# A change to a kernel

A Trainium2 kernel in raw Bass. Each change is traced through the code before it is run; then its result is given, and at the end why.

## The inputs

From the reference program:

~~~python
D_MODEL = 1024
BATCH = 1
SEQ = 256
DEPTH = 2
GRID_W = 64
CTX_LEN = 256
D_MIX = 1024
HEAD_DIM = 64
EPS = 1e-6
A_GROUPS = 4
A_WIDTH = A_GROUPS * HEAD_DIM
CHUNK = 128
B_HEADS = 8
B_KV_HEADS = 2
B_GROUP = B_HEADS // B_KV_HEADS
B_WIDTH = B_HEADS * HEAD_DIM
B_KV_WIDTH = B_KV_HEADS * HEAD_DIM
Q_BLOCK = 128
ATTN_SCALE = HEAD_DIM ** -0.5
ROPE_THETA = 10000.0
HALF_ROT = HEAD_DIM // 2
ROPE_FREQS = HALF_ROT // 2
C_HEADS = 4
C_WIDTH = C_HEADS * HEAD_DIM
M_CHUNK = 128
F_BIAS_LO = 3.0
F_BIAS_HI = 6.0
SPLIT_SIZES = (A_WIDTH, A_WIDTH, A_WIDTH,
               B_WIDTH, B_KV_WIDTH, B_KV_WIDTH, B_WIDTH,
               C_WIDTH, C_WIDTH, C_WIDTH, C_WIDTH, C_WIDTH, 4 * C_HEADS)
D_IN = 3 * A_WIDTH + 2 * B_WIDTH + 2 * B_KV_WIDTH + 5 * C_WIDTH + 4 * C_HEADS
N_MIXERS = 2
N_A_LAYERS = (DEPTH + 1) // 2
N_B_LAYERS = DEPTH // 2
ATTN_SCALE_2 = HEAD_DIM ** -0.5
A_DILATED = ((128, 1), (512, 4), (2048, 16))
A_N_GROUPS = 3
B_HEADS_2 = D_MODEL // HEAD_DIM
def setup_inputs(seed=0):
    out = dict(first_inputs(seed))
    for name, value in second_inputs(seed + 1).items():
        if name != "x":
            out[name + "_2"] = value
    return out
def setup_inputs(seed=0):
    import zlib
    import numpy as np
    out = dict(_drawn_inputs(seed))
    spreads = {}
    factors = {'b_ada': 4.506,
     'g_norm': 5.502,
     'b_s': 8.0,
     'g_q': 8.0,
     'g_k': 8.0,
     'g_head': 8.0,
     'norm_mix_2': 8.0,
     'norm_ffn_2': 4.813,
     'rel_bias_2': 4.696,
     'a_q_norm_2': 8.0,
     'a_k_norm_2': 8.0,
     'b_f_bias_2': 8.0,
     'b_q_norm_2': 8.0,
     'b_k_norm_2': 8.0,
     'router_group_b_2': 7.751,
     'router_expert_b_2': 8.0}
    for name, (base, spread) in spreads.items():
        noise = np.random.default_rng([zlib.crc32(name.encode()), seed]).standard_normal(out[name].shape)
        drawn = base * np.exp(spread * noise) if base else spread * noise
        out[name] = __import__('jax').numpy.asarray(drawn.astype(out[name].dtype))
    for name, factor in factors.items():
        out[name] = (out[name] * factor).astype(out[name].dtype)
    return out
~~~

## The kernel

This version passes the check below. Parts that the changes do not touch are left out, as marked.

~~~python
from contextlib import ExitStack
import numpy as np
import concourse.bass as bass
from concourse import mybir
F32 = mybir.dt.float32
F32R = mybir.dt.float32r
ALU = mybir.AluOpType
ACT = mybir.ActivationFunctionType
AX = mybir.AxisListType
D = 1024
KB = D // 128
T = 4
# ... lines 13 to 19 left out
D_IN = 3344
# ... lines 21 to 43 left out
MODS_DURING = ((0, 1, 2), (10, 11))
GROUPS = ([(2, 4, 0), (2, 4, 1), (0, 2, 0), (0, 2, 1)], [(2, 4, 0), (2, 4, 1)])
UNITS_BLOCK1 = 20
def max_steps(group):
    t0, blocks, _ = group
# ... lines 49 to 60 left out
        for kind, layer, c in MODS_BEHIND[0].get(n, ()):
# ... lines 62 to 68 left out
    for n, (lo, hi) in enumerate(CHUNKS):
        chunk("win", 1, lo, hi)
        for kind, layer, c in MODS_BEHIND[1].get(n, ()):
# ... lines 72 to 94 left out
def build(nc, A, out):
    es = ExitStack()
    with es:
# ... lines 98 to 101 left out
        X = sb("X", T * D).rearrange("p (t d) -> p t d", t=T)
# ... lines 103 to 106 left out
        Pf = sb("P", T * D_IN)
        P = Pf.rearrange("p (t d) -> p t d", t=T)
# ... lines 109 to 115 left out
        acc = sb("acc", 4 * 512).rearrange("p (a s n) -> p a s n", a=2, s=2)
# ... lines 117 to 127 left out
        K = sb("K", NK)
        VA, VB, VD = sb("VA", NVA), sb("VB", 48), sb("VD", 96)
        vrows = Qf[:, 4000:4384]
        silu_c = sb("silu_c", 40)
# ... lines 132 to 149 left out
        PTf = sb("PT", 2 * 768)
        PT = PTf.rearrange("p (a n) -> p a n", a=2)
# ... lines 152 to 155 left out
        WB = [split(f"WB_{i}", 2048, at).rearrange("p (c s n) -> p c s n", c=2, s=2)
              for i, at in enumerate((gr_at, pt_at + 4 * 1024))]
# ... lines 158 to 162 left out
        ps = es.enter_context(nc.psum_tensor("ps", [128, 4096], F32))[:, :]
        hankel = nc.dram_tensor("hankel", [2, 3, 48, HANKEL], F32).ap()
        def bank(b, lo=0, hi=512):
            return ps[:, b * 512 + lo:b * 512 + hi]
        ident = K[:, K_ID:K_ID + 128]
        ones = K[:, K_ONE:K_ONE + 128]
# ... lines 169 to 172 left out
        def sm(cols):
            pos[0] += cols
            assert pos[0] <= 1000, pos
# ... lines 176 to 193 left out
        def S(name):
            if name not in sem:
                sem[name] = es.enter_context(nc.semaphore(name))
            return sem[name]
        full = [S(f"slot_full_{i}") for i in range(RING)]
        hk_hi = [S(f"hk_hi_{i}") for i in range(6)]
        hk_lo = [S(f"hk_lo_{i}") for i in range(4)]
        items = ring_items()
        for name in ("const_in", "rows_in", "rows_late", "x_in", "oh_in", "chain_dve", "chain_act", "pe_freed", "dve_freed",
# ... lines 203 to 209 stand in the diff
                     "groups", "perm_T", "perm_T_sb", "px", "px_act", "px_dve", "lf_abs", "lf_ln", "lf", "cums", "cums_sb", "x_tile", "gained", "moe_y", "yg", "y_rows", "logits_T", "logits_sb",
                     "args_exp", "vw", "kv", "states", "qk", "z", "z_T", "z_T_sb", "from_state", "inter", "num", "num_used"):
            S(name)
# ... lines 213 to 215 left out
            def up(self, name, k=1):
                self.n[name] = self.n.get(name, 0) + k
                return self.n[name]
            def at(self, name):
                return self.n.get(name, 0)
# ... lines 221 to 224 left out
        for n, it in enumerate(flat):
# ... lines 226 to 231 left out
        for n, it in enumerate(flat):
            per_slot[n % RING] += 2 if it[0] == "moe" and it[3] < 2 else 1
            fills.append(per_slot[n % RING])
        def dma_item(sp, n):
# ... lines 236 to 240 left out
            else:
                kind, layer, lo, hi, half = it
                w = A[{"ada": "w_ada", "ada2": "w_ada_2", "win": "w_in", "wout": "w_out", "awin": "a_w_in_2",
# ... lines 244 to 249 left out
        for n, it in enumerate(flat):
            kind = it[0]
            if kind == "ada":
# ... lines 253 to 255 left out
            if kind == "ada2":
# ... lines 257 to 275 left out
            elif kind in ("wout", "awout", "bwout"):
# ... lines 277 to 281 left out
                released.append(("outp", outs + tiles - 1 if it[2] == 0 else outs))
# ... lines 283 to 295 left out
        def ada_copy_at(a):
            return acc[:, a % 2, a // 2 % 2, :]
# ... lines 298 to 306 left out
        GI = Pf[:, 13092:13096].bitcast(mybir.dt.int32)
# ... lines 308 to 312 left out
        def _(sp):
# ... lines 314 to 326 left out
            def late_rows():
# ... lines 328 to 336 left out
                for a, name in enumerate(("a_q_norm_2", "a_k_norm_2", "b_q_norm_2", "b_k_norm_2")):
# ... lines 338 to 342 left out
            while n < len(flat):
# ... lines 344 to 362 left out
                if part < 2:
                    d4 = slot(n).rearrange("p (k w n) -> p k w n", k=4, w=2)
                    for w, name in enumerate(("w_gate_2", "w_up_2")):
# ... lines 366 to 372 left out
            for t in LAT:
                sp.wait_ge(S("x_tile"), X_MOE[1] - 3 + t)
                sp.dma_start(out[0, (t - 2) * 128:(t - 1) * 128, :], X[:, t, :]).then_inc(S("out_done"), 16)
# ... lines 376 to 382 stand in the diff
        O = X[:, 0:2, :].rearrange("p t (k n) -> p (t k) n", n=256)
        NCUM = split("NCUM", 384, q_at + 4 * 4608)
        CUM = Qf[:, 4992:5024].rearrange("p (t h) -> p t h", t=2)
        R = Pf[:, 12288:13056]
        GT = Pf[:, 13056:13088]
# ... lines 388 to 390 left out
        XR = Pf[:, 4096:6144].rearrange("p (k n) -> p k n", k=KB)
# ... lines 392 to 396 left out
        def mixer_units(ch):
            first = "awin" if ch < 18 else "bwin"
            at = [m for m, it in enumerate(flat) if it[0] == first][0]
            return units_at[at] + 2 * (ch if ch < 18 else ch - 18)
        def block_weights(kind, l, chunks, k, n):
            lo = chunks[n][1]
            it = index[(kind, l, lo, lo + 512, k // 4)]
            return slot(it)[:, 512 * (k % 4):512 * (k % 4) + 512], it
        rounded = split("rounded", 400, p_at + 4 * 12672)
        def win_block(q):
# ... lines 407 to 409 left out
            cols = slice((k % 4) * w, (k % 4) * w + w)
# ... lines 411 to 413 left out
        jrev = rounded[:, 0:128]
        ident_r, causal, both = rounded[:, 0:128], [rounded[:, 128:256], rounded[:, 256:384]], rounded[:, 384:400]
        PB = [Ef[:, 0:1024], PTf[:, 0:1024]]
# ... lines 417 to 429 stand in the diff
            return [(g, t, a) for g, group in enumerate(GROUPS[l]) for t, a in max_steps(group)]
        def dilated_chunks(half):
            out_ = []
# ... lines 433 to 450 stand in the diff
                cols = 256 if g == 0 else 128
                src = bass.AP(tensor=base.tensor, offset=base.offset, ap=[[1, 128], [HANKEL, 2], [1, cols]])
# ... lines 453 to 459 stand in the diff
                table(1, v, HBL[:, v], hk_lo[v])
            for v in range(24):
                pool.wait_ge(S("scores"), UNITS_BLOCK1 + v + 1)
# ... lines 463 to 467 left out
            nc.gpsimd.tensor_copy(ident_r, ident).then_inc(S("rounded"), 1)
            nc.gpsimd.tensor_copy(rounded[:, 128:384], K[:, K_MU:K_MU + 256]).then_inc(S("rounded"), 1)
            nc.gpsimd.tensor_copy(both, K[:, K_H:K_H + 16]).then_inc(S("rounded"), 1)
        def act_block2(act, c, link, norm, transposed_rows, evict, from_dve, rstd_small, exponentials, row_sums, row_logs, gate_rows_out, s_):
            def split_x(n, half):
                act.wait_ge(S("xt_act"), 4 * n + 2 * half - 2)
                act.wait_ge(S("xt_dve"), 4 * n + 2 * half - 2)
                ks = slice(4 * half, 4 * half + 4)
                s_.activation(YP[:, 0, ks], XR[:, ks], ACT.Copy).then_inc(S("y_hi"), 1)
            def high_of(item_kind, chunks, first, n, k):
                if n == len(chunks):
                    return
                q = 8 * (first + n) + k
                w, it = block_weights(item_kind, 0, chunks, k, n)
# ... lines 482 to 487 left out
            def entrance(item_kind, chunks, first, x):
                for half in range(2):
                    split_x(x, half)
                    for k in (2 * half, 2 * half + 1):
                        high_of(item_kind, chunks, first, 0, k)
            def qkv(item_kind, chunks, first, gain, beside=None):
                def high(n, k):
                    high_of(item_kind, chunks, first, n, k)
                def transposed(dst, col):
                    for t in range(2):
                        act.wait_ge(S("p2a"), c.up("p2a"))
                        s_.activation(dst[:, :, 128 * t:128 * t + 128],
                                      bank(4 + t).rearrange("p (a n) -> p a n", a=4), ACT.Identity,
                                      scale=G2[:, col:col + 1]).then_inc(S("a2p"), 1)
                def out(kind, dst, t):
                    if kind == "v":
                        evict(dst[:, t, :], lambda b: b)
                    else:
                        u = c.up("evict") - 1
                        act.wait_ge(S("proj"), u + 1)
                        s_.activation(PTf[:, 512 * t:512 * t + 512], bank(u % 4), ACT.Copy)
                        s_.activation(Ef[:, 512 * t:512 * t + 512], bank(u % 4), ACT.Square).then_inc(S("evict"), 1)
                act.wait_ge(S("pv"), c.at("units"))
                before = None
                for n, (kind, _, dst) in enumerate(chunks):
# ... lines 513 to 516 left out
                    if before is not None:
# ... lines 518 to 526 left out
                assert before is None
            def dilated_attention(half):
                c.up("row_max", 12)
                for u in range(12):
                    cols = 384 if u % 3 == 0 else 256
                    s_.activation(PB2[:, u % 2, :, 0:cols], exponentials(u, cols), ACT.Exp).then_inc(S("probs"), 1)
                    if half == 0 and u >= 8:
                        high_of("awin", dilated_chunks(1), 9, 0, u - 8)
            def forget_attention():
                for p in range(8):
                    row_sums(p, 8, NM2, RS2, [(i, lo, hi, 16 * i + 2 * p + t) for i in range(2)
                                              for t, (lo, hi) in enumerate(((0, 128), (128, 384)))])
                row_logs(RS2)
                for p in range(8):
                    x = exponentials(p, 384)
                    for i in range(2):
                        for b, cols in enumerate((slice(0, 256), slice(256, 384))):
# ... lines 544 to 603 left out
            act.wait_ge(S("pv"), c.at("units"))
# ... lines 605 to 607 left out
            def log_sigmoid():
                act.wait_ge(S("lf_abs"), 1)
                link(s_.activation(BB[:, 0:32], BB[:, 0:32], ACT.Exp, scale=-1.0))
                s_.activation(BB[:, 0:32], BB[:, 0:32], ACT.Ln, bias=ones[:, 0:1]).then_inc(S("lf_ln"), 1)
# ... lines 612 to 615 left out
        def dve_block2(dve, c, invert_rstd, link, to, tt, ts, from_act, from_pe, ada_ops, ada_cols, pending, mods, norm, row_max, split_max, columns_of, out_proj, v):
# ... lines 617 to 654 left out
                        ops = ada_ops("ada2", 1, mod[n // 3])
# ... lines 656 to 681 left out
            def moe(i):
# ... lines 683 to 751 left out
                def sorted_tokens(half):
# ... lines 753 to 757 left out
                    ks = slice(4 * half, 4 * half + 4)
# ... lines 759 to 767 left out
                link(v.reciprocal(e1, e1))
# ... lines 769 to 780 left out
                def gated(place, n):
                    cols = slice(512 * n, 512 * n + 512)
                    tt(YG[:, place, cols], bank(4 + 2 * place + n), GR[:, 0, cols], ALU.mult).then_inc(S("yg"), 1)
                for x, (s, e) in enumerate(EXPERTS):
                    us = [(t, 2 * (x % 2) + t, unit_moe(i, x, t)) for t in PLACES[s]]
                    for t, u, n in us:
                        dve.wait_ge(S("moe_exp"), n)
                        h_, col = Ef[:, 256 * u:256 * u + 256], 16 * t + 4 * s + e
                        link(v.scalar_tensor_tensor(h_, h_, 1.0, bank(u, 0, 256), ALU.add, ALU.mult))
                        v.scalar_tensor_tensor(h_, h_, GT[:, col:col + 1], bank(u, 256, 512), ALU.mult, ALU.mult
# ... lines 791 to 794 left out
                    for t, u, n in us:
                        dve.wait_ge(S("moe_hT"), n)
                        h_ = slice(256 * u, 256 * u + 256)
# ... lines 798 to 801 left out
                    if x == N_EXP - 2:
                        dve.wait_ge(S("gate_rows_sb"), c.up("gate_rows_sb"))
# ... lines 804 to 827 left out
                    row_max([nm], row_banks(u, 4), lambda y: [y[:, :, 0:256].rearrange("p i (t n) -> p i t n", t=2)])
            def dilated_shift(p, at):
                dve.wait_ge(S("max_T"), c.up("max_T"))
                v.tensor_reduce(SHIFT3[:, p % 2], bank(at)[0:33, :].rearrange("p (x q) -> p q x", x=2), AX.X, ALU.min
# ... lines 832 to 846 stand in the diff
                def maxima(p):
                    nm = DILATED_MAX[p % 2]
                    to("max_rows", tt(nm[3], nm[1], nm[2], ALU.min))
# ... lines 850 to 852 left out
                dilated_row_step(3)
                dilated_shift(0, 4)
                ada_cols()
# ... lines 856 to 865 stand in the diff
                    if g == 0 and p > 0:
                        finals(4 * half + p - 1, bank(4 + (p - 1) % 2))
                    if half == 0 and u >= 8:
                        low_of("awin", dilated_chunks(1), 9, 0, u - 8)
                    c.up("pv")
                    next(ops, None)
# ... lines 872 to 878 stand in the diff
                    row_step(p, 8, nm[:, p])
                dve.wait_ge(S("row_log"), c.up("row_log"))
                link(tt(NM2, NM2, RS2, ALU.subtract))
# ... lines 882 to 884 left out
                def shift_of(p):
# ... lines 886 to 888 left out
                    tt(SHIFT2[:, p % 2].rearrange("p (c q) -> p c q", c=3), rows(bank(6, 0, 128), 3), bc(K[:, at:at + 3], 128), ALU.mult
                       ).then_inc(S("shift_rows"), 1)
                def out_of(p):
                    dve.wait_ge(S("pv"), c.at("pv"))
                    to("o_used", v.tensor_copy(O[:, p, :], bank(4 + p % 2, 0, 256)))
                shift_of(0)
                for p in range(8):
# ... lines 896 to 899 left out
                    c.up("pv")
# ... lines 901 to 906 left out
            mods("ada2", 1)
# ... lines 908 to 930 left out
        def pe_block2(pe, c, mm, tp, ada, norm_by_tile, unit, project, from_dve, head, max_rows_transposed, row_bank, gate_rows, out_proj, gate_sets):
            gate_sets[0] = 1
            def passes(dst, x, w, start, stop_):
                for n, (a, b) in enumerate(((0, 0), (0, 1), (1, 0))):
                    ins = mm(dst, x(a), w(b), start=(start and n == 0), stop=(stop_ and n == 2))
                return ins
            def qkv(item_kind, chunks, first, x, mod=False, beside={}):
                before = None
                tokens = [[YP[:, :, :, 128 * t:128 * t + 128] for t in range(2)] for _ in chunks]
# ... lines 940 to 942 left out
                for n in range(len(chunks)):
                    us = [c.up("proj") - 1 for _ in range(2)]
                    pe.wait_ge(S("evict"), us[1] - 3)
                    for k in range(8):
# ... lines 947 to 960 left out
                        if k == 5 and before in ("q", "k"):
                            pe.wait_ge(S("o_used"), c.at("o_used"))
# ... lines 963 to 978 left out
            def moe(i):
# ... lines 980 to 1002 left out
                for k in range(KB):
                    if k == 4:
                        pe.wait_ge(S("gate_rows_sb"), 3 + 2 * i + 2)
# ... lines 1006 to 1085 left out
            def row_scores(q, k, idx, n, ahead, more, sums=False):
                b = row_bank(n, ahead, sums)
                for lo, hi, t in ((0, 128, 0), (128, 384, 1)):
                    for i in range(2):
                        mm(bank(b + i, lo, hi), q[head(i), idx, 128 * t:128 * t + 128], k[head(i), idx, 0:hi - lo],
                           start=(t == 0), stop=False)
                more(b).then_inc(S("row_scores"), 1)
            def transposed_scores(q, k, idx, u, p, more):
                for lo, hi, kb in ((0, 256, 0), (256, 384, 1)):
                    for i in range(2):
                        mm(bank(2 * (u % 2) + i, lo, hi), k[head(i), idx, 128 * kb:128 * kb + 128],
                           q[head(i), idx, 128 * kb:256], start=(kb == 0), stop=False)
                more(2 * (u % 2))
                for i in range(2):
                    ins = mm(bank(2 * (u % 2) + i, 0, 384), ones_r[head(i), :], SHIFT2[head(i), p % 2], start=False, stop=True)
                ins.then_inc(S("scores"), 1)
            def dilated_attention(half):
                def rows_of(u):
# ... lines 1104 to 1106 left out
                    if g > 0:
                        b = row_bank(u, 4)
                        for t in range(2):
                            for i in range(2):
                                at = slice(128 * t, 128 * t + 128)
                                mm(bank(b + i)[:, at], DQT[head(i), 4 * g + p, at], DKT[head(i), 4 * g + p, at],
# ... lines 1113 to 1125 left out
                def scores_of(u):
# ... lines 1127 to 1130 left out
                    blocks = ((0, 256, 0, 0), (256, 384, 1, 128)) if g == 0 else ((0, 128, 0, 0), (128, 256, 1, 128))
                    for lo_, hi_, kb, at in blocks:
                        for i in range(2):
                            mm(bank(b + i, lo_, hi_), DKT[head(i), 4 * g + p, 128 * kb:128 * kb + 128],
                               DQT[head(i), 4 * g + p, at:at + hi_ - lo_], start=(kb == 0), stop=False)
# ... lines 1136 to 1143 left out
                    for i in range(2):
# ... lines 1145 to 1148 left out
                        else:
                            ins = mm(bank(b + i, 0, 256).rearrange("p (a n) -> p a n", a=2), one, even_odd(m),
                                     start=False, stop=True)
                    ins.then_inc(S("scores"), 1)
                def values_of(u):
                    p, g = u // 3, u % 3
# ... lines 1155 to 1176 stand in the diff
                                 (3, lambda t: even_odd(bank(at, 256, 512)[0:33, :])[:, t])):
                        for t in range(2):
                            col = 2 * n + t
                            ins = tp(o(t), DM[p % 2][:, col:col + 33])
                    ins.then_inc(S("max_T"), 1)
                for u in range(4):
                    rows_of(u)
                maxima_transposed(0, 4)
                ada(1, bank(5, 0, 8))
                for u in range(12):
                    p, g = u // 3, u % 3
                    if g == 0:
                        pe.wait_ge(S("shift_rows"), c.up("shift_rows"))
                    if u >= 2:
                        pe.wait_ge(S("probs"), probs0 + u - 1)
                    scores_of(u)
# ... lines 1193 to 1208 stand in the diff
                def rows_of(p):
                    def bias(b):
                        for i in range(2):
                            hot = both[:, 2 * p + i:2 * p + i + 1].to_broadcast([128, 128])
# ... lines 1213 to 1223 left out
                def values_of(p):
                    pe.wait_ge(S("probs"), probs0 + p + 1)
                    if p >= 2:
                        pe.wait_ge(S("o_used"), used0 + p - 1)
                    o = bank(4 + p % 2)
                    for kb, (lo, hi) in enumerate(((0, 256), (256, 384))):
                        for i in range(2):
                            at = 128 * (2 * (p % 4) + i) + 64
                            ins = mm(o[head(i), 128 * kb:256], FV[:, kb, p // 4, at:at + 64], PB2[:, p % 2, i, lo:hi],
                                     start=(kb == 0), stop=(kb == 1))
                    ins.then_inc(S("pv"), 1)
                probs0 = c.up("probs", 8) - 8
                used0 = c.up("o_used", 8) - 8
                pe.wait_ge(S("rounded"), 5)
# ... lines 1238 to 1240 left out
                for p in range(8):
                    pe.wait_ge(S("shift_rows"), c.up("shift_rows"))
# ... lines 1243 to 1248 left out
                pe.wait_ge(S("o_used"), used0 + 8)
# ... lines 1250 to 1267 left out
            def sums_of_log_sigmoid():
# ... lines 1269 to 1271 left out
                mm(bank(6, 256, 384)[0:16, :], LF[:, 0:16], ones, start=True, stop=False)
                mm(bank(6, 256, 384)[0:16, :], LF[:, 16:32], tri[0], start=False, stop=True)
                mm(bank(6, 384, 400), tri[0], LF[:, 0:16], start=True, stop=True)
                mm(bank(6, 400, 416), ones, LF[:, 0:16], start=True, stop=False)
# ... lines 1276 to 1285 left out
        XS = Pf[:, 0:T * D].rearrange("p (t d) -> p t d", t=T)
        KD = PTf[:, 0:1024].rearrange("p (t a n) -> p t a n", t=T, a=2)
# ... lines 1288 to 1302 left out
        def _(pool):
# ... lines 1304 to 1307 left out
            nc.gpsimd.tensor_copy(ones_r, ones).then_inc(S("rounded"), 1)
            pool.wait_ge(S("hk_sb"), 1)
            pool.dma_start(hankel.rearrange("a g c j -> c (a g) j"),
                           Qf[0:48, 0:6 * HANKEL].rearrange("c (g j) -> c g j", g=6)).then_inc(S("hk_out"), 16)
            pool.wait_ge(S("hk_out"), 16)
# ... lines 1313 to 1347 left out
        def _(act):
            c = Count()
            s_ = nc.scalar
            def link(ins):
                ins.then_inc(S("chain_act"), 1)
                act.wait_ge(S("chain_act"), c.up("chain_act"))
# ... lines 1354 to 1372 left out
            act.dma_start(Pf[0:33, 5000:5000 + 3 * HANKEL], A["bucket_onehot"]).then_inc(S("oh_in"), 16)
# ... lines 1374 to 1378 left out
            s_.activation(silu_c[:, 0:24], VA[:, 0:24], ACT.Tanh, scale=0.5).then_inc(S("silu_e"), 1)
# ... lines 1380 to 1430 left out
            def first_layer_rows(scale, shift):
# ... lines 1432 to 1438 left out
                act.wait_ge(S("hk_out"), 16)
# ... lines 1440 to 1466 left out
            def post(l, ci, L):
                if ci == 0:
                    from_dve()
                    link(s_.activation(BB[:, 0:32], BB[:, 0:32], ACT.Exp, scale=-1.0))
                    s_.activation(BB[:, 0:32], BB[:, 0:32], ACT.Ln, bias=ones[:, 0:1]).then_inc(S("a2d"), 1)
# ... lines 1472 to 1482 left out
            def exponentials(u, cols):
                n = c.up("units") - 1
                act.wait_ge(S("scores"), n + 1)
                if u >= 2:
                    act.wait_ge(S("pv"), n - 1)
# ... lines 1488 to 1499 left out
            def attention_block1(l, logs):
# ... lines 1501 to 1503 left out
                def sums(n):
# ... lines 1505 to 1524 left out
            def block1(l):
# ... lines 1526 to 1532 left out
                for k, (lo, hi) in enumerate(CHUNKS):
# ... lines 1534 to 1547 left out
                for half, w in enumerate((CQ, CV)):
# ... lines 1549 to 1560 left out
                for kb in (0, 1, 6, 7):
                    evict(XT[:, kb, L[0] * 128:512], lambda b: b[:, L[0] * 128:512])
            def gate_rows_out(n):
                for s in range(n):
                    act.wait_ge(S("gate_rows"), c.up("gate_rows"))
                    s_.activation(GR[:, s, :], ps[:, 2048 + 1024 * s:3072 + 1024 * s], ACT.Copy
                                  ).then_inc(S("gate_rows_sb"), 1)
# ... lines 1568 to 1572 left out
        def _(dve):
            c = Count()
            v = nc.vector
            def link(ins):
                ins.then_inc(S("chain_dve"), 1)
                dve.wait_ge(S("chain_dve"), c.up("chain_dve"))
            def to(name, ins):
                ins.then_inc(S(name), 1)
                dve.wait_ge(S(name), c.up(name))
            def tt(out_, a, b, op):
                return v.tensor_tensor(out_, a, b, op)
            def ts(out_, a, s1, s2=None, op0=ALU.mult, op1=ALU.add):
                return v.tensor_scalar(out_, a, s1, s2, op0, op1) if s2 is not None else \
# ... lines 1586 to 1595 left out
            link(v.memset(silu_c, 0.0))
# ... lines 1597 to 1600 left out
            to("vec_cols", v.tensor_copy(VD, bank(6, 128, 224)))
            dve.wait_ge(S("silu_e"), 1)
            link(ts(silu_c[:, 0:24], silu_c[:, 0:24], 0.5, 0.5))
# ... lines 1604 to 1611 stand in the diff
                    w = slot(n).rearrange("p (k n) -> p k n", k=4)
# ... lines 1613 to 1619 stand in the diff
                                ins = v.scalar_tensor_tensor(o, w[:, kk, :], sc, o, ALU.mult, ALU.add)
                            if (kk, s) != (3, len(sides) - 1):
                                link(ins)
# ... lines 1623 to 1625 left out
            def ada(kind, l, ch):
                for _ in ada_ops(kind, l, ch):
                    pass
                ada_cols()
                a = c.up("ada") - 1
                pending.append((kind, l, ch, a, bank(6 + a % 2, 0, 8)))
            def ada_cols():
                if pending:
                    kind, l, ch, a, b = pending.pop()
                    dve.wait_ge(S("ada_cols"), a + 1)
                    src = b.rearrange("p (s j) -> p s j", s=2)
                    if kind == "ada":
# ... lines 1638 to 1646 left out
            def ada_sums(flushes, chunks):
                dve.wait_ge(S("ada_cols0"), flushes)
                for l, ch in chunks:
# ... lines 1650 to 1652 left out
            def mods(kind, l):
                ada_cols()
                if kind == "ada":
# ... lines 1656 to 1660 left out
                else:
                    for s, (at, col) in enumerate(((VNM, 8), (VNF, 32))):
                        ins = v.scalar_tensor_tensor(A2[:, l, s, :], M2[:, l, col:col + 8], 1.0,
# ... lines 1664 to 1667 left out
            def invert_rstd(tiles):
                r_ = rstd[:, tiles[0]:tiles[-1] + 1]
                from_act()
                to("d2a", v.reciprocal(r_, r_))
# ... lines 1672 to 1674 left out
            def transposed_block(k, tiles, scale, shift, dst=None):
                dve.wait_ge(S("xs_T"), c.up("xs_T", 2))
                for s in ((0, 1) if len(tiles) == 4 else (0,)):
                    lo, hi = (256, 512) if s == 0 else (0, 256)
                    ins = v.tensor_scalar(XT[:, k, lo:hi] if dst is None else dst[:, k, :], bank(k, lo, hi), scale(s)[:, k:k + 1],
# ... lines 1680 to 1810 left out
            def columns_of(kind, l, ch, b):
                pending.append((kind, l, ch, c.up("ada") - 1, b))
                ada_cols()
            def attention_block1(l, gate_exponents):
                groups, chunks, steps = GROUPS[l], MODS_DURING[l], row_steps(l)
                ops = (op for ch in chunks for op in ada_ops("ada2", 0, ch))
# ... lines 1817 to 1829 left out
                def shift(g):
                    at = K_D1 + 4 * (g % 2)
                    tt(SHIFT1[g % 2].rearrange("p (c q) -> p c q", c=4), rows(bank(5, 0, 128), 4), bc(K[:, at:at + 4], 128), ALU.mult
                       ).then_inc(S("shift_rows"), 1)
                def finals(g):
                    t0, _, kv = groups[g]
                    dve.wait_ge(S("pv"), c.at("pv"))
                    to("o_used", v.tensor_copy(P[:, t0:t0 + 2, BQ + 256 * kv:BQ + 256 * kv + 256],
                                               bank(4).rearrange("p (t n) -> p t n", t=2)))
# ... lines 1839 to 1872 left out
            def out_proj(tiles, side, behind=None):
                dve.wait_ge(S("gate_rows_sb"), c.up("gate_rows_sb", len(set(side(t) for t in tiles))))
                for t in tiles:
                    for n in range(2):
                        u = c.up("outp") - 1
                        dve.wait_ge(S("outp"), u + 1)
# ... lines 1879 to 2020 left out
            def mlstm(l):
# ... lines 2022 to 2027 left out
                def scaled_state(n):
# ... lines 2029 to 2033 left out
                    e = PTf[:, 260 * (n % 2):260 * (n % 2) + 260].rearrange("p (a r n) -> p r a n", a=2, r=2)
                    to("inter", tt(e, by_half(n, 65), bc(inter[:, 4 * q:4 * q + 4].rearrange("p (a r) -> p r a", a=2), 65),
                                   ALU.mult))
                def normalized(n):
# ... lines 2038 to 2040 left out
                    e = PTf[:, 260 * (n % 2):260 * (n % 2) + 260].rearrange("p (h n) -> p h n", h=4)
# ... lines 2042 to 2046 left out
                    link(v.reciprocal(dn, dn))
# ... lines 2048 to 2064 left out
            for g in range(3):
                dve.wait_ge(S("hk_ps"), g + 1)
# ... lines 2067 to 2071 left out
            to("hk_sb", ins)
# ... lines 2073 to 2077 left out
            mods("ada", 0)
            block1(0)
            block1(1)
            dve_block2(dve, c, invert_rstd, link, to, tt, ts, from_act, from_pe, ada_ops, ada_cols, pending, mods, norm, row_max, split_max, columns_of, out_proj, v)
        @block.tensor
        def _(pe):
# ... lines 2084 to 2093 left out
            pe.wait_ge(S("vec_cols"), 1)
            def ada(sides, to=None):
                a, n = c.up("ada") - 1, c.up("ada_dve")
                pe.wait_ge(S("dve_freed"), 2 * n)
# ... lines 2098 to 2104 stand in the diff
                a = ada_index(l, ch)
                for half in range(2):
                    n = index[("ada", l, 512 * ch, 512 * ch + 512, half)]
                    item_ready(pe, n)
                    w = slot(n).rearrange("p (k n) -> p k n", k=4)
                    for k in range(4):
                        ins = mm(ada_rows_at(a)[32 * k:32 * k + 32, :], silu_c[:, 4 * half + k:4 * half + k + 32], w[:, k, :],
                                 start=(half == 0), stop=(half == 1))
                    ins.then_inc(S("ada_used"), 1)
            def ada_row_cols(chunks):
# ... lines 2115 to 2117 left out
                for l, ch in chunks:
# ... lines 2119 to 2124 left out
            def norm(tiles, blocks=range(KB)):
                for k in blocks:
# ... lines 2127 to 2136 left out
            def norm_by_tile(tiles):
                complete = c.up("x_tile", len(tiles))
                def transposes(t, blocks):
                    for k in blocks:
# ... lines 2141 to 2158 left out
            def project(b, t, its, lo, hi, width, kk=4, lhs=lambda kb, t: XT[:, kb, 128 * t:128 * t + 128], blocks=range(KB)):
                for half, n in enumerate(its):
                    item_ready(pe, n)
                    w = slot(n)[:, 0:kk * width].rearrange("p (k n) -> p k n", k=kk)
                    for k in range(kk):
                        if half * kk + k not in blocks:
# ... lines 2165 to 2168 left out
            def project_split(n):
                w = CHUNKS[n][1] - CHUNKS[n][0]
                us = [c.up("proj") - 1 for _ in range(T)]
                for k in range(KB):
# ... lines 2173 to 2177 left out
                    for t in range(T):
                        if k == 0 and us[t] >= 4:
                            pe.wait_ge(S("evict"), us[t] - 3)
                        b, cols = bank(us[t] % 4, 0, w), slice(128 * t, 128 * t + 128)
# ... lines 2182 to 2190 left out
            def head(i):
                return slice(64 * i, 64 * i + 64)
# ... lines 2193 to 2205 left out
            def attention_block1(l):
                groups, chunks = GROUPS[l], MODS_DURING[l]
                units = [(g, kb) for g, (_, blocks, _) in enumerate(groups) for kb in range(blocks)]
                steps = row_steps(l)
                def step(n):
                    g, t, a = steps[n]
                    t0, blocks, kv = groups[g]
# ... lines 2213 to 2219 left out
                def transposed_scores(u):
                    g, kb = units[u]
# ... lines 2222 to 2229 left out
                def values(u):
                    g, kb = units[u]
                    _, blocks, kv = groups[g]
                    pe.wait_ge(S("probs"), probs0 + u + 1)
                    if kb == 0 and g > 0:
                        pe.wait_ge(S("o_used"), c.up("o_used"))
# ... lines 2236 to 2238 left out
                    ins.then_inc(S("pv"), 1)
                pe.wait_ge(S("rounded"), 1)
# ... lines 2241 to 2244 left out
                for u, (g, kb) in enumerate(units):
                    if kb == 0:
                        pe.wait_ge(S("shift_rows"), c.up("shift_rows"))
# ... lines 2248 to 2259 left out
                pe.wait_ge(S("o_used"), c.up("o_used"))
                for _ in chunks[1 if len(steps) > 8 else 0:]:
                    ada(1)
            def gate_rows(cols):
                for s, col in enumerate(cols):
# ... lines 2265 to 2267 left out
                    ins.then_inc(S("gate_rows"), 1)
            def out_proj(kind, l, tiles, lhs, last_blocks=None):
                pe.wait_ge(S("evict"), c.at("proj"))
                for t in tiles:
                    for n in range(2):
# ... lines 2273 to 2284 left out
                        ins.then_inc(S("outp"), 1)
# ... lines 2286 to 2341 left out
            def block1(l):
# ... lines 2343 to 2369 left out
                mm(bank(7, 32, 64), ones, LF, start=True, stop=True).then_inc(S("p2d"), 1)
# ... lines 2371 to 2424 left out
            for g in range(3):
                mm(bank(g, 0, HANKEL)[0:48, :], RELB[0:33, :], Pf[0:33, 5000 + g * HANKEL:5000 + (g + 1) * HANKEL],
                   start=True, stop=True).then_inc(S("hk_ps"), 1)
# ... lines 2428 to 2431 left out
            pe.wait_ge(S("hk_sb"), 1)
# ... lines 2433 to 2451 left out
        for half, at in ((0, s // 64), (1, s % 64)):
# ... lines 2453 to 2497 left out
~~~

## The check

Each version is built for the chip and then run in the instruction-level simulator with its race detector on. The run must end, and the outputs must be finite and agree with the reference within bounds. A version can fail by a data race, a semaphore race, a deadlock, NaN or inf, wrong values, a read of memory that it has not written, or a refusal by the build. The simulator fills memory that was never written with NaN and refuses most reads of bytes that still belong to an earlier tile.

## Change 1, to the kernel above

~~~diff
--- before.py
+++ after.py
@@ -203,7 +203,7 @@
                      "vec_T", "vec_cols", "silu_e", "silu_done", "ada_sums", "ada_cols", "mods_done",
                      "sq_sum", "xs", "xs_T", "xt_act", "xt_dve", "proj", "evict", "a2d", "d2a", "p2d", "d2p",
                      "p2a", "a2p", "row_scores", "row_max", "row_sum", "row_log", "max_rows", "max_T", "shift_rows", "scores", "probs",
-                     "pv", "o_used", "ones_in", "rounded", "gate_rows", "gate_rows_sb", "yT", "yT_act", "yT_dve", "outp", "hk_ps", "hk_sb", "hk_out", "hk_in",
+                     "pv", "o_used", "rounded", "gate_rows", "gate_rows_sb", "yT", "yT_act", "yT_dve", "outp", "hk_ps", "hk_sb", "hk_out", "hk_in",
                      "moe_gu", "moe_exp", "moe_hid", "moe_T", "moe_hT", "w_hi", "w_lo", "w_used", "h_lo", "x_hi", "x_lo",
                      "out_done", "chain_pool", "gf_in", "rel_in", "moe_dve", "vec_in", "ada_used", "ada_rows_sb", "ada_sums_done", "ada_cols0", "x_in_0", "x_in_1", "x_in_2", "x_in_3",
                      "bz_tanh", "bz_silu", "zm_exp", "b_hi", "b_lo", "b_used", "y_hi", "y_lo", "gains", "xt_hi", "xt_lo", "win_lo", "win_used",
@@ -376,7 +376,7 @@
             sp.wait_ge(S("out_done"), 32)
         DQT = Pf[:, 0:3072].rearrange("p (a n) -> p a n", a=12)
         DKT = Pf[:, 3072:6144].rearrange("p (a n) -> p a n", a=12)
-        DV = Pf[:, 6144:12672].rearrange("p (t g n) -> p t g n", t=2, g=3)
+        DV = Pf[:, 6144:9216].rearrange("p (t g n) -> p t g n", t=2, g=3)
         FQT = Pf[:, 0:2048].rearrange("p (a n) -> p a n", a=8)
         FKT = Pf[:, 3072:5120].rearrange("p (a n) -> p a n", a=8)
         FV = Pf[:, 6144:10496].rearrange("p (t g n) -> p t g n", t=2, g=2)
@@ -417,13 +417,11 @@
         SHIFT1 = [split(f"SHIFT1_{n}", 512, p_at + 4 * (2 * n * D_IN + AV)) for n in range(2)]
         PB2 = Ef.rearrange("p (u i n) -> p u i n", u=2, i=2)
         SHIFT2 = split("SHIFT2", 768, pt_at).rearrange("p (u n) -> p u n", u=2)
-        RINV2 = acc[:, 0, 1, 0:256]
+        RINV2 = PTf[:, 768:1024]
         SHIFT3 = SHIFT2.rearrange("p u n -> p (u n)")[0:33, 0:512].rearrange("p (u n) -> p u n", u=2)
         DILATED_MAX = [[z.rearrange("p (i n) -> p i n", i=2)[:, :, 2 * n:2 * n + 2] for n in range(4)] for z in DM]
         def even_odd(ap):
             return ap.rearrange("p (n a) -> p a n", a=2)
-        def values_and_ones(chain, h, i):
-            return chain[:, 128 * h:128 * h + 128] if i else chain[:, 128 * h + 64:128 * h + 192]
         def row_banks(n, ahead):
             return (0, 2, 4, 6)[n % 4] if n < ahead else 6
         def row_steps(l):
@@ -433,18 +431,13 @@
             for g in range(3):
                 lo = g * 3072 + half * 512
                 out_ += [("q", lo, DQT[:, 4 * g:4 * g + 4, :]), ("k", lo + 1024, DKT[:, 4 * g:4 * g + 4, :]),
-                         ("v", lo + 2048, DV[:, :, g, 64:1088].rearrange("p t (h n) -> p t h n", h=8)[:, :, :, 0:64])]
+                         ("v", lo + 2048, DV[:, :, g])]
             return out_
         def forget_chunks():
             return [(kind, 1024 * a + 512 * h, (FQT[:, 4 * h:4 * h + 4, :], FKT[:, 4 * h:4 * h + 4, :],
                                                  FV[:, :, h, 64:1088].rearrange("p t (h n) -> p t h n", h=8)[:, :, :, 0:64])[a])
                     for a, kind in enumerate("qkv") for h in range(2)]
         def pool_block2(pool):
-            def ones_between(region, blocks):
-                chain = region.rearrange("p (b n) -> p b n", b=blocks)
-                nc.gpsimd.memset(chain[:, :, 0:1024].rearrange("p b (h n) -> p b h n", h=8)[:, :, :, 0:64], 1.0
-                                 ).then_inc(S("ones_in"), 1)
-                nc.gpsimd.memset(chain[:, :, 1024:1088], 1.0).then_inc(S("ones_in"), 1)
             def table(part, v, dst, sem_):
                 pair, g = v // 3, v % 3
                 base = hankel[part, g, 16 * g + 2 * pair:16 * g + 2 * pair + 2, :]
@@ -453,7 +446,6 @@
                 pool.dma_start(dst[:, :, 0:cols], src.bitcast(F32R)).then_inc(sem_, 16)
             pool.wait_ge(S("x_tile"), X_BLOCK1)
             nc.gpsimd.tensor_copy(jrev, K[:, K_J:K_J + 128]).then_inc(S("rounded"), 1)
-            ones_between(Pf[:, 6144:12672], 6)
             for v in range(6):
                 table(0, v, HBH[:, v], hk_hi[v])
             for v in range(4):
@@ -832,15 +824,8 @@
                                 ).then_inc(S("shift_rows"), 1)
             def finals(p, b):
                 dve.wait_ge(S("pv"), c.at("pv"))
-                for i in range(2):
-                    o, s = slice(64 * i, 64 * i + 64), slice(64 - 64 * i, 128 - 64 * i)
-                    link(v.reciprocal(RINV2[o, :], b[s, 256 * i:256 * i + 256]))
-                for i in range(2):
-                    o = slice(64 * i, 64 * i + 64)
-                    ins = tt(O[o, p, :], b[o, 256 * i:256 * i + 256], RINV2[o, :], ALU.mult)
-                    if i == 0:
-                        link(ins)
-                to("o_used", ins)
+                link(v.reciprocal(RINV2, b[:, 256:512]))
+                to("o_used", tt(O[:, p, :], b[:, 0:256], RINV2, ALU.mult))
             def dilated_attention(half):
                 chunks = range(6 * half + 3, 6 * half + 6)
                 ops = (op for ch in chunks for op in ada_ops("ada2", 1, ch))
@@ -856,10 +841,8 @@
                 for u in range(12):
                     p, g = u // 3, u % 3
                     if g == 2 and p < 3:
-                        if p > 0:
-                            columns_of("ada2", 1, chunks[p - 1], bank(5 - p % 2, 0, 8))
                         maxima(p + 1)
-                        dilated_shift(p + 1, 6)
+                        dilated_shift(p + 1, 5 - p % 2)
                     if u + 4 < 12:
                         dilated_row_step(u + 4)
                     next(ops, None)
@@ -872,7 +855,9 @@
                 finals(4 * half + 3, bank(5))
                 for _ in ops:
                     pass
-                columns_of("ada2", 1, chunks[2], bank(6, 0, 8))
+                dve.wait_ge(S("ada_cols"), c.at("ada") + 3)
+                for n, ch in enumerate(chunks):
+                    columns_of("ada2", 1, ch, bank(6, 8 * n, 8 * n + 8))
             def forget_attention():
                 nm = NM2.rearrange("p (i q t) -> p q i t", i=2, t=2)
                 for p in range(8):
@@ -1155,22 +1140,23 @@
                     pe.wait_ge(S("probs"), probs0 + u + 1)
                     if g == 0 and p >= 2:
                         pe.wait_ge(S("o_used"), used0 + p - 1)
-                    b = bank(4 + p % 2)
-                    for i, h in enumerate((2 * p, 2 * p + 1)):
-                        o = b[:, 256 * i:256 * i + 256]
-                        for kb in range(2):
-                            weights = values_and_ones(DV[:, kb, g], h, i)
-                            if g == 0:
-                                lo, hi = ((0, 256), (256, 384))[kb]
-                                ins = mm(o[:, 128 * kb:256], weights, PB2[:, u % 2, i, lo:hi], start=(i == 0 and kb == 0), stop=False)
-                            else:
-                                ins = mm(even_odd(o)[:, kb], weights, PB2[:, u % 2, i, 128 * kb:128 * kb + 128],
-                                         start=False, stop=(g == 2 and i == 1 and kb == 1))
+                    o, sums = bank(4 + p % 2, 0, 256), bank(4 + p % 2, 256, 512)
+                    for kb in range(2):
+                        for to in (o, sums):
+                            for i in range(2):
+                                at = 64 * (2 * p + i)
+                                weights = DV[:, kb, g, at:at + 64] if to is o else ones[:, 0:64]
+                                if g == 0:
+                                    lo, hi = ((0, 256), (256, 384))[kb]
+                                    ins = mm(to[head(i), 128 * kb:256], weights, PB2[:, u % 2, i, lo:hi],
+                                             start=(kb == 0 and to is o), stop=False)
+                                else:
+                                    ins = mm(even_odd(to[head(i), :])[:, kb], weights, PB2[:, u % 2, i, 128 * kb:128 * kb + 128],
+                                             start=False, stop=(g == 2 and kb == 1 and to is sums))
                     ins.then_inc(S("pv"), 1)
                 probs0 = c.up("probs", 12) - 12
                 used0 = c.up("o_used", 4) - 4
                 pe.wait_ge(S("rounded"), 2)
-                pe.wait_ge(S("ones_in"), 2)
                 def maxima_transposed(p, at):
                     pe.wait_ge(S("max_rows"), c.up("max_rows"))
                     for n, o in ((0, lambda t: bank(at, 128 * t, 128 * t + 128)[0:33, :]),
@@ -1193,16 +1179,14 @@
                     if g == 2 and p < 3:
                         if p > 0:
                             pe.wait_ge(S("o_used"), used0 + p)
-                            ada(1, bank(5 - p % 2, 0, 8))
-                        maxima_transposed(p + 1, 6)
+                        maxima_transposed(p + 1, 5 - p % 2)
                     if u > 0:
                         values_of(u - 1)
-                    if g == 2 and p < 3:
-                        pe.wait_ge(S("shift_rows"), c.at("shift_rows") + 1)
                     if u + 4 < 12:
                         rows_of(u + 4)
                 values_of(11)
-                ada(1, bank(6, 0, 8))
+                for n in range(3):
+                    ada(1, bank(6, 8 * n, 8 * n + 8))
                 if half == 1:
                     pe.wait_ge(S("o_used"), used0 + 4)
             def forget_attention():
@@ -1604,8 +1588,9 @@
             to("silu_done", tt(silu_c[:, 0:24], silu_c[:, 0:24], VA[:, 0:24], ALU.mult))
             pending = []
             def ada_ops(kind, l, ch):
-                b_ = c.up("ada_dve") % 2
-                sides = ((0, 0), (1, 8)) if kind == "ada" else ((0, 16),)
+                a_ = c.up("ada_dve")
+                assert kind == "ada2"
+                sides = ((0, 16),)
                 for half in range(2):
                     n = index[(kind, l, ch * 512, ch * 512 + 512, half)]
                     item_ready(dve, n)
@@ -1613,7 +1598,7 @@
                     for kk in range(4):
                         k = half * 4 + kk
                         for s, col in sides:
-                            o, sc = acc[:, b_, s, :], silu_c[:, col + k:col + k + 1]
+                            o, sc = acc[:, a_ % 2, a_ // 2 % 2, :], silu_c[:, col + k:col + k + 1]
                             if k == 0:
                                 ins = v.tensor_scalar(o, w[:, kk, :], sc, None, ALU.mult)
                             else:
@@ -2098,7 +2083,7 @@
                 to = bank(6 + a % 2, 0, 8) if to is None else to
                 for s in range(sides):
                     for j in range(4):
-                        ins = mm(to[:, 4 * s + j:4 * s + j + 1], acc[:, n % 2, s, 128 * j:128 * j + 128],
+                        ins = mm(to[:, 4 * s + j:4 * s + j + 1], acc[:, n % 2, n // 2 % 2, 128 * j:128 * j + 128],
                                  ones[:, 0:1], start=True, stop=True)
                 ins.then_inc(S("ada_cols"), 1)
             def ada_rows(l, ch):
~~~

### Trace

1. Hunks in order.
 - Name list: `ones_in` goes.
 - `DV`: `Pf[:, 6144:12672]` becomes `6144:9216`, so n = 512.
 - `RINV2`: `acc[:, 0, 1, 0:256]` becomes `PTf[:, 768:1024]`; `values_and_ones` goes.
 - v chunks: destination `DV[:, :, g]`.
 - Pool: `ones_between` and its call go.
 - `finals`: one reciprocal of columns 256:512, one multiply.
 - DVE `dilated_attention`: maxima banks `5 - p % 2` instead of 6; three `columns_of` at the end in bank 6.
 - PE: values and sums as separate 64-row products; waits on `ones_in` and early `shift_rows` go; three `ada` at the end.
 - `ada_ops` and PE `ada`: four `acc` buffers by `n % 2, n // 2 % 2`, and an assert on `"ada2"`.

2. DV shape. 3072 = 2·3·512, so `DV[:, :, g]` is [128, 2, 512] and `dst[:, t, :]` is [128, 512], the shape of the evicted bank. Head h = 2p+i lies at 64h, and the reader uses `at = 64 * (2 * p + i)`: p=0 reads 0 and 64, p=3 reads 384 and 448. Layouts agree. `FV` keeps its 1088 pitch; its reader takes `128 * (...) + 64`, exactly where `forget_chunks` stores values. It never reads the gaps that held ones, so the lost memset leaves no unwritten read there.

3. Ones operand. `ones[:, 0:64]` is K data, already used as stationary operand in `mm(bank(7, 32, 64), ones, LF...)`. Is the dtype mixed with `PB2`? `SHIFT2` comes from `split` and is paired with `ones_r`, while `PB2` is a view of `Ef` paired with `FV`, a view of `Pf`. K and P both come from `sb`. The new pairing is the plain fp32 one. The body of `mm` is left out.

4. PSUM flags. Group p=0, u=0, bank 4: kb=0 issues o with i=0, `start=True`, on partitions 0–63, then i=1 on 64–127. The Trainium skill's PSUM page says a first matmul clears bits over the whole 2 KiB bank on the written quadrants only. Thus i=1 leaves i=0 intact, and bits for columns 256:512 are clear too. The sums products with `start=False` then overwrite. At kb=1, columns 128:256 of each half accumulate. For g=1 and g=2, `even_odd(to[head(i), :])[:, kb]` is [64, 128] with step 2, adding to written elements. Does any later start clear a partial sum? `start=(kb == 0 and to is o)` occurs only under g == 0, before the sums. Closed.

5. `finals`. Values for head i are on partitions 64i, sums beside them on the same partitions. `reciprocal(RINV2, b[:, 256:512])` then `tt(O[:, p, :], b[:, 0:256], RINV2, ...)` has one PSUM input and one SBUF input, legal on the Vector engine. The read after write is covered by `link`, and `to("o_used", ...)` covers completion.

6. RINV2 place. PT has 1536 columns. `SHIFT2` takes 0:768 and `WB_1` starts at 1024, so 768:1024 is between them. ACT does write there: `PTf[:, 512 * t:512 * t + 512]` for t=1. Can half 1's first q eviction meet `finals(3)` of half 0? ACT waits `pv` and `proj`, and PE waits `o_used` at the end only for half 1. The first projection, however, needs all eight k with low parts. The DVE loop prepares k=0..3 at u=8..11 (`low_of(..., u - 8)`); k=4..7 remain for DVE after `finals`, whose `to` waits for completion. Thus `proj` follows `finals(3)`. The exact DVE lines for k=4..7 are left out, but three weight passes need the low parts. Half 1 to forget has PE's explicit `o_used` wait.

7. Maxima banks. PE at u=2 transposes into bank 5, u=5 into 4, u=8 into 5.
 - u=2: bank 5 last held the initial `ada` columns and row 2's scores. DVE reads both before `maxima(1)`, which PE awaits by `max_rows`.
 - u=5: bank 4 held group 0. PE waits `used0 + 1`; DVE gives it in `finals(0)` at u=3, after `pv` reaches three (PE `values_of(2)` at u=3).
 - u=8: bank 5 held group 1. PE waits `used0 + 2`, given at DVE u=6.
 
 DVE's read of bank 5 at u=2 runs beside `values_of(1)` in bank 4 and `rows_of(6)` in 6/7. Then PE waits `shift_rows` at u=3, and `values_of(3)` starts bank 5 only at u=4. At u=5 the read is of bank 4 beside `values_of(4)` in bank 5. At u=8 it is bank 5 beside `values_of(7)` in bank 4. No collision, so the removed early `shift_rows` wait, which protected bank 6 from `rows_of`, has no remaining duty.

8. Deadlock around u=5. PE needs `finals(0)`; DVE at u=5 needs `max_T`; ACT needs scores 3 and 4 already issued. DVE reaches `maxima(2)` after row step 8, whose scores PE issued at u=4. The chain advances.

9. End of a half. PE issues three `ada` after `values_of(11)` into `bank(6, 8 * n, ...)`. Bank 6's last row scores are row 11 (issued at u=7), read before `maxima(3)`, awaited at PE u=8. Each column is a complete start/stop product, so bit clearing harms nothing. DVE drains `ops` first, then waits `c.at("ada") + 3`, so it reads bank 6 only after all three writes. The count is one initial plus three, formerly one plus two plus one: equal. PE's `dve_freed` waits are met before DVE blocks.

10. Acc buffers. Counts run equally on DVE and PE, giving (1,0), (0,1), (1,1), (0,0), repeating every four. At most one pending plus three new chunks are live: four distinct buffers. The next half's first reuse is of a chunk whose `ada_cols` DVE already awaited. Before, reuse distance was two; four asks less. RINV2 had to leave `acc[:, 0, 1]`, since that buffer is now used, and it did.

11. The assert. Could an `"ada"` call reach `ada_ops`? PE has `ada_rows` consuming `"ada"` ring items with `ada_used`, and printed callers of `ada_ops` with constants pass `"ada2"`. PE's printed new-style reads index one buffer per chunk, and printed calls are `ada(1)`. Some callers are left out. Overlap with `ada_copy_at`, which already uses all four buffers, also depends on left-out block 1 lines.

12. Pool. Without the memsets, `rounded` still counts `ones_r` then `jrev`, and PE waits 2. No printed wait on `ones_in` remains.

13. Weighing: no fault is found. The riskiest new access is RINV2 in `PTf[:, 768:1024]` against ACT's t=1 copy. It is closed by DVE's `to("o_used", ...)` preceding the low parts that the next `proj` needs. The forecast is a pass, with residual risk in left-out users of `acc` and PT.

Verdict before the run: it passes the check (chance of passing: 84 in 100).

### Result

The version passed the check. It also gave the right result on a Trainium2 chip.

## Why change 1 passed

A near version failed with a data race:

~~~text
PsumBankConflict: PSUM bank conflict (core 0): DVE READ(ps) and the earlier PE WRITE(ps) both use PSUM bank 7, partitions 0-31, and nothing orders them: the earlier instruction is PE instruction #2531 and engine DVE is only synchronized with PE instructions through #2527.
Prior Instruction I-9954 :  PE Matmult out=[dt.float32@ps_set+3977:[[4096, 128], [1, 1]]] in=[dt.float32@K_set+768:[[1230, 128], [1, 1]], dt.float32@acc_set+384:[[2048, 128], [1, 128]]] start_tensor_calc=True stop_tensor_calc=True tile_size=(128, 128) tile_position=(0, 0)  update:S[ada_cols]++1
[cut]
~~~

From that version to this one:

~~~diff
--- before.py
+++ after.py
@@ -418,5 +418,5 @@
         PB2 = Ef.rearrange("p (u i n) -> p u i n", u=2, i=2)
         SHIFT2 = split("SHIFT2", 768, pt_at).rearrange("p (u n) -> p u n", u=2)
-        RINV2 = acc[:, 0, 1, 0:256]
+        RINV2 = PTf[:, 768:1024]
         SHIFT3 = SHIFT2.rearrange("p u n -> p (u n)")[0:33, 0:512].rearrange("p (u n) -> p u n", u=2)
         DILATED_MAX = [[z.rearrange("p (i n) -> p i n", i=2)[:, :, 2 * n:2 * n + 2] for n in range(4)] for z in DM]
@@ -846,6 +846,4 @@
                     if u + 4 < 12:
                         dilated_row_step(u + 4)
-                    if u in (6, 10):
-                        columns_of("ada2", 1, chunks[u // 4 - 1], bank(7, 384 + u, 392 + u))
                     next(ops, None)
                     if g == 0 and p > 0:
@@ -858,5 +856,7 @@
                 for _ in ops:
                     pass
-                columns_of("ada2", 1, chunks[2], bank(6, 0, 8))
+                dve.wait_ge(S("ada_cols"), c.at("ada") + 3)
+                for n, ch in enumerate(chunks):
+                    columns_of("ada2", 1, ch, bank(6, 8 * n, 8 * n + 8))
             def forget_attention():
                 nm = NM2.rearrange("p (i q t) -> p q i t", i=2, t=2)
@@ -1185,8 +1185,7 @@
                     if u + 4 < 12:
                         rows_of(u + 4)
-                    if u in (5, 9):
-                        ada(1, bank(7, 385 + u, 393 + u))
                 values_of(11)
-                ada(1, bank(6, 0, 8))
+                for n in range(3):
+                    ada(1, bank(6, 8 * n, 8 * n + 8))
                 if half == 1:
                     pe.wait_ge(S("o_used"), used0 + 4)
@@ -1590,6 +1589,7 @@
             pending = []
             def ada_ops(kind, l, ch):
-                b_ = c.up("ada_dve") % 2
-                sides = ((0, 0), (1, 8)) if kind == "ada" else ((0, 16),)
+                a_ = c.up("ada_dve")
+                assert kind == "ada2"
+                sides = ((0, 16),)
                 for half in range(2):
                     n = index[(kind, l, ch * 512, ch * 512 + 512, half)]
@@ -1599,5 +1599,5 @@
                         k = half * 4 + kk
                         for s, col in sides:
-                            o, sc = acc[:, b_, s, :], silu_c[:, col + k:col + k + 1]
+                            o, sc = acc[:, a_ % 2, a_ // 2 % 2, :], silu_c[:, col + k:col + k + 1]
                             if k == 0:
                                 ins = v.tensor_scalar(o, w[:, kk, :], sc, None, ALU.mult)
@@ -2084,5 +2084,5 @@
                 for s in range(sides):
                     for j in range(4):
-                        ins = mm(to[:, 4 * s + j:4 * s + j + 1], acc[:, n % 2, s, 128 * j:128 * j + 128],
+                        ins = mm(to[:, 4 * s + j:4 * s + j + 1], acc[:, n % 2, n // 2 % 2, 128 * j:128 * j + 128],
                                  ones[:, 0:1], start=True, stop=True)
                 ins.then_inc(S("ada_cols"), 1)
~~~

The change could most easily have broken at the PSUM bank taking the three `ada` results while DVE reads row scores. The near version called `ada(1, bank(7, 385 + u, 393 + u))` right after `rows_of(u + 4)`. The message's output, `ps_set+3977`, is bank 7 column 393: the fourth column written at u = 5. PE #2531 is four instructions past #2527, and one `ada` is four products, so #2527 is likely the last product of row 9. DVE waits for those scores and reads the bank pair 6 and 7; the message does not name the reading instruction, but `dilated_row_step(9)` is likely. Separate columns do not help: the Trainium skill's PSUM page puts the conflict at bank and quadrant.

Here `for n in range(3): ada(1, bank(6, 8 * n, 8 * n + 8))` follows `values_of(11)`. Row 11 is read at DVE u = 7, before `maxima(3)`, and PE waits for `max_rows` at u = 8, so no row read is open. In the other direction, `dve.wait_ge(S("ada_cols"), c.at("ada") + 3)` holds DVE until all three writes finish.

Delaying the products keeps three sums alive; `acc[:, a_ % 2, a_ // 2 % 2, :]` gives four buffers. `RINV2` had to leave `acc[:, 0, 1]`, now one of them.

The trace in hindsight. Step 9 decided it: row 11's read precedes the `max_rows` that PE awaits, and DVE waits for all three `ada` results. Step 13 ranked `RINV2` as riskiest, while the near run's fault was the place of `ada`, which step 9 had closed. Step 6 rests on left-out DVE lines for k = 4 to 7, step 3 on the left-out body of `mm`, and step 11 on left-out callers of `ada_ops` and left-out block 1 lines. The simulator pass settles that none of these raised a race, a build refusal or the assert there; the separate chip run gave the right result.

To carry over. When small products are moved among row scores in PSUM, check that another engine's reads of that whole bank are ordered with them both ways, whatever the columns. If the products are delayed instead, count the source buffers that must stay alive until they run.
